# A change to a kernel

A Trainium2 kernel in raw Bass. Each change is traced through the code before it is run; then its result is given, and at the end why.

## The inputs

From the reference program:

~~~python
D_MODEL = 1024
BATCH = 1
SEQ = 1024
DEPTH = 1
N_HEADS = 8
N_KV_HEADS = 2
HEAD_DIM = 64
ATTN_WIDTH = N_HEADS * HEAD_DIM
CONV_CH = D_MODEL - ATTN_WIDTH
N_IDX_HEADS = 8
IDX_DIM = 64
TOPK_MAX = 256
CONV_K = 31
D_FF = 4 * D_MODEL
ROPE_THETA = 500000.0
Q_BLOCK = 128
EPS = 1e-6
SPLITS = (ATTN_WIDTH, N_KV_HEADS * HEAD_DIM, N_KV_HEADS * HEAD_DIM,
          N_IDX_HEADS * IDX_DIM, IDX_DIM, N_IDX_HEADS, 2 * CONV_CH)
D_IN = ATTN_WIDTH + 4 * N_KV_HEADS * HEAD_DIM // 2 + N_IDX_HEADS * IDX_DIM + IDX_DIM + N_IDX_HEADS + 2 * CONV_CH
CHUNK = 64
MIX_WIDTH = D_MODEL
POOL_WIDTH = D_MODEL // 2
POOL_GROUPS = 4
POOL_GROUP_DIM = POOL_WIDTH // POOL_GROUPS
POOL_WINDOWS = (2, 4, 8, 16)
GDN_WIDTH = MIX_WIDTH - POOL_WIDTH
GDN_HEADS = 4
GDN_HEAD_DIM = GDN_WIDTH // GDN_HEADS
CONV_WIDTH = 4
D_FF_2 = 4 * D_MODEL
IN_WIDTH = POOL_WIDTH + 4 * GDN_WIDTH + 2 * GDN_HEADS
_drawn_inputs = setup_inputs
def setup_inputs(seed=0):
    out = dict(first_inputs(seed))
    for name, value in second_inputs(seed + 1).items():
        if name != "x":
            out[name + "_2"] = value
    return out
def setup_inputs(seed=0):
    import zlib
    import numpy as np
    out = dict(_drawn_inputs(seed))
    spreads = {}
    factors = {'b_ada': 3.071,
     'g_mix': 8.0,
     'conv_b': 30.944,
     'conv_norm_g': 23.09,
     'conv_norm_b': 43.07,
     'g_mlp': 5.419,
     'norm_mix_2': 3.5,
     'gdn_norm_2': 22.654,
     'norm_mlp_2': 11.621,
     'norm_final_2': 7.854,
     'pool_scale_2': 3.428}
    for name, (base, spread) in spreads.items():
        noise = np.random.default_rng([zlib.crc32(name.encode()), seed]).standard_normal(out[name].shape)
        drawn = base * np.exp(spread * noise) if base else spread * noise
        out[name] = __import__('jax').numpy.asarray(drawn.astype(out[name].dtype))
    for name, factor in factors.items():
        out[name] = (out[name] * factor).astype(out[name].dtype)
    return out
~~~

## The kernel

This version passes the check below. Parts that the changes do not touch are left out, as marked.

~~~python
from contextlib import ExitStack
import numpy as np
import concourse.bass as bass
from concourse import mybir
ALU = mybir.AluOpType
ACT = mybir.ActivationFunctionType
AX = mybir.AxisListType
F32 = mybir.dt.float32
F32R = mybir.dt.float32r
I32 = mybir.dt.int32
P = 128
S = 1024
D = 1024
NT = S // P
NK = D // P
HALF = 512
DFF = 4 * D
EPS = 1e-6
NH, NKV, HD = 8, 2, 64
# ... lines 20 to 22 left out
ROT = HD // 4
HROT = ROT // 2
# ... lines 25 to 39 left out
IDX_TILES = [t for t in range(NT) if (t + 1) * P > TOPK]
# ... lines 41 to 45 left out
VEC = {}
# ... lines 47 to 50 left out
    VEC[_name] = (_n, _n + _rows)
    _n += _rows
NVEC = _n
def build(nc, a, out):
    with ExitStack() as ctx:
        sems = {}
        def sem(name):
            if name not in sems:
                sems[name] = ctx.enter_context(nc.semaphore(name))
            return sems[name]
        BASE = 16512
        AX_, ARAW, AWHI, AWLO, AH, AU, AC = (BASE + 1024 * n for n in (0, 32, 48, 64, 80, 144, 176))
        def at(name, shape, dt, offset):
            return nc.alloc_sbuf_tensor_at(name, shape, dt, offset=offset).ap()
        K1 = 1024
        x = at("x", [P, NT, D], F32, AX_)
        raw = at("raw", [P, 4, 1024], F32, ARAW)
        w_hi = at("w_hi", [P, 4, 1024], F32R, AWHI)
        w_lo = at("w_lo", [P, 4, 1024], F32R, AWLO)
        h_hi = at("h_hi", [P, NK, S], F32R, AH)
        h_lo = at("h_lo", [P, NK, S], F32R, AH + 32 * K1)
        xn = at("xn", [P, NT, D], F32, AU)
        h_f = at("h_f", [P, NK, S], F32, AH + 32 * K1)
# ... lines 74 to 107 left out
        ident = small("ident", [P, P])
        ones = small("ones", [P, P])
        vec = small("vec", [P, P])
        cw = small("cw", [P, P])
        cw2 = small("cw2", [P, TAPS * 12])
        mod = small("mod", [P, 6 * NK])
        csil = small("csil", [P, NK])
        eps = small("eps", [P, 1])
        zero = small("zero", [P, 1])
        scl = small("scl", [P, 2, NK])
# ... lines 118 to 120 left out
        cosv = small("cosv", [P, NT, HROT])
# ... lines 122 to 144 left out
        AD = off[0]
        tmp2 = at("tmp2", [P, 2, HALF], F32, AD)
# ... lines 147 to 159 left out
        junk = at("junk", [P, 2, D], F32, AD + 4 * K1)
# ... lines 161 to 171 stand in the diff
        zc = at("zc", [P, GH, S], F32, AU + 16 * K1)
# ... lines 173 to 183 left out
        for i, base in enumerate((AH, AH + 32 * K1, AWHI)):
# ... lines 185 to 187 left out
        ps = nc.alloc_psum_tensor("ps", [P, 8, HALF], F32).ap()
        def v3(ap, n):
            return ap.rearrange("p (n m) -> p n m", n=n)
        def vcol(name, i=0):
            return vec[:, VEC[name][0] + i:VEC[name][0] + i + 1]
        def vcols(name):
            return vec[:, VEC[name][0]:VEC[name][1]]
        def kp(name):
# ... lines 196 to 203 stand in the diff
            if kind == "tm":
# ... lines 205 to 209 left out
            else:
                c0 = COL_CU + (j % 2) * CONV_CH + (j // 2) * P
                cu_slot[j] = len(used)
# ... lines 213 to 234 stand in the diff
        assert len(used) == W_FIRST
        raw_in = [sem(f"raw_in{r}") for r in range(4)]
# ... lines 237 to 255 left out
        PAIRED = [("x", 0), ("x", 1), ("z", 0), ("x", 2), ("z", 1), ("x", 3), ("z", 2), ("z", 3)]
# ... lines 257 to 263 stand in the diff
            ch_read.append({"pool": ("pool_u", c + 1), "qkv": ("taps", 3 * (c + 1)), "z": ("z_silu", c + 1)}[kind])
            ch_free.append({"pool": ("pm_out", c + 1), "qkv": ("l2_done", c + 1) if c < 2 * GH else ("conv_silu", c + 1),
# ... lines 266 to 268 left out
        SETS = 3
# ... lines 270 to 309 left out
        PER_CU = len(INDEX) // len(INDEX_CU)
# ... lines 311 to 321 left out
        LN_BANK = (1, 7)
# ... lines 323 to 331 stand in the diff
                n = NH * t + i
                MICRO.append(("scores", t, i))
                if 1 <= t < NT - 1 and i == 4:
                    MICRO.append(("split_q", t + 1, 0))
# ... lines 336 to 343 stand in the diff
                    MICRO.append(("wsplit", WSPLIT_SLOTS[n], 0))
                MICRO.append(("exp", t, i))
                MICRO += [(kind, half, 0) for kind, half in LN_SLOTS.get(n, [])]
                if n:
                    MICRO.append(("values",) + last)
                for ti, at_slots in TOPK_SLOTS.items():
# ... lines 350 to 357 stand in the diff
                if t and i == 1:
                    MICRO.append(("out", t - 1, 0))
# ... lines 360 to 368 left out
        for kind, t, i in MICRO:
            if kind == "scores":
                unit_of[kind, t, i] = len(units)
                units.append(("masked", NH * t + i + 1))
# ... lines 373 to 379 stand in the diff
                    tp_of[t, i, g] = len(tp_free)
                    n_out += 1
# ... lines 382 to 386 left out
            if kind == "out":
# ... lines 388 to 390 left out
                tp_count.append(n_full)
            if kind == "gate":
# ... lines 393 to 402 stand in the diff
        block = ctx.enter_context(nc.Block())
        @block.sync
        def _(sp):
            n = 0
# ... lines 407 to 413 stand in the diff
                with sp.Fori(0, GROUPS) as g:
                    for s in range(8):
                        sp.wait_ge(sem("split_done"), g * 8 + (freed0 + s - 3))
                        if s < 4:
                            dst = v3(raw[:, s, :], NK)
                            src = up[:, :, bass.ds(g * 512 + s * P, P)]
                        else:
                            j, kk = (s - 4) // 2, s % 2
                            dst = v3(raw[:, s - 4, :], 2)
                            src = down[:, :, bass.ds(g * 4 + 2 * kk, 2), j * HALF:(j + 1) * HALF].rearrange("l p k n -> (l p) k n")
                        sp.dma_start(dst, src).then_inc(raw_in[s % 4], 16)
# ... lines 425 to 439 left out
        def _(pool):
# ... lines 441 to 476 left out
            for n, (kind, _, (n1, n2)) in enumerate(slots):
# ... lines 478 to 496 left out
                if m == M_OUT:
# ... lines 498 to 501 left out
                                    ALU.subtract).then_inc(sem("pool_step"), 1)
# ... lines 503 to 510 stand in the diff
                                pool.wait_ge(sem("score_full"), unit_of["scores", t - 2, NH - 1] + 1)
                            g.tensor_tensor(q_hi[:, t % 2], qT[:, :, tok], zero.unsqueeze(2).to_broadcast([P, 4, P]),
                                            ALU.add).then_inc(sem("q_hi"), 1)
# ... lines 514 to 516 left out
                        if kind == "conv":
                            for d, (unit, tap, taps) in enumerate(DIAGS):
                                if t <= CONV_K * unit + tap < i:
# ... lines 520 to 524 left out
                                    for dst, col in zip((diag_hi, diag_lo), cols):
                                        g.tensor_tensor(dst[:, d % 2, 0:taps, :],
# ... lines 527 to 532 stand in the diff
                    split(m, n, n1 * n2)
                m += 1
            def mlp(k, n0, m0, before):
                def slot(g, s):
                    r = s % 4
                    pool.wait_ge(raw_in[r], g * 32 + (16 * (n0 // 4) + 16 * (s // 4 + 1)))
                    g_.tensor_tensor(w_hi[:, r, :], raw[:, r, :], zero.to_broadcast([P, 1024]),
                                     ALU.add).then_inc(sem("w_hi_done"), 1)
                    pool.wait_ge(sem("w_hi_done"), g * 8 + (m0 + s + 1))
# ... lines 542 to 640 left out
                        pool.wait_ge(prep_sem("mm", t), prep_count("mm", t, "turn"))
                        pool.wait_ge(prep_sem("pool", t), prep_count("pool", t, "t0"))
                    else:
                        pool.wait_ge(prep_sem("mm", t), prep_count("mm", t, f"z{l - 1}"))
# ... lines 645 to 651 left out
        def _(act):
# ... lines 653 to 668 left out
            s.activation(sinv, angt[:, 0], ACT.Sin).then_inc(sem("sines"), 1)
            s.activation(angt[:, 1], angt[:, 0], ACT.Sin, scale=0.5).then_inc(sem("sines"), 1)
# ... lines 671 to 683 left out
            def paired_stats(half, i, src_wait):
# ... lines 685 to 692 left out
                if PAIRED[i] == ("z", 3):
# ... lines 694 to 707 stand in the diff
                act.wait_ge(sem("norm_turned"), 2 * NK * k + u + 1)
# ... lines 709 to 717 stand in the diff
                s.activation(pr_qi[:, t, 0:IDX_N], ps[:, t, 0:IDX_N], ACT.Copy).then_inc(sem("tm_out0"), 1)
            for t in range(NT):
                act.wait_ge(sem("tm_full"), NT + t + 1)
                s.activation(pr_qi[:, t, IDX_N:NH * HD], ps[:, t, 0:KI_AT], ACT.Copy).then_inc(sem("tm_out1"), 1)
# ... lines 722 to 728 left out
            def turn(n0, hi, whole):
                for n in range(n0, n0 + 10):
                    act.wait_ge(sem("pr_tp"), n + 1)
                    s.activation(turned(n), ps[:, 4 + n % 4, :], ACT.Copy).then_inc(sem("pr_turned"), 1)
# ... lines 733 to 735 left out
            def relu_step(n):
# ... lines 737 to 741 left out
                s.activation(relu[:, n % 2, 0:w], ps[:, 4 + 2 * (n % 2):6 + 2 * (n % 2), :]
                             .rearrange("p a b -> p (a b)")[:, 0:w], ACT.Relu,
                             scale=HD ** -0.5).then_inc(sem("relu_done"), 1)
# ... lines 745 to 757 left out
            for t in range(NT):
# ... lines 759 to 761 left out
                s.activation(pr_q[:, t, :].rearrange("p (j h d) -> p h j d", h=2, d=HD),
                             ps[:, t, :].rearrange("p (h j d) -> p h j d", h=2, d=HD),
                             ACT.Copy).then_inc(sem("tm_outq"), 1)
            for t in range(NT):
                act.wait_ge(sem("tm_full"), 3 * NT + t + 1)
                s.activation(pr_k[:, t, :], ps[:, t, 0:P], ACT.Copy).then_inc(sem("tm_outk"), 1)
# ... lines 768 to 773 stand in the diff
                s.activation(glu_hi[:, NCC - 1 - c, :], glu[:, NCC - 1 - c, :], ACT.Copy).then_inc(sem("rounded"), 1)
            for kind, t, i in MICRO:
                w = (t + 1) * P
                cols = slice(t * HALF, (t + 1) * HALF)
                if kind == "turn":
                    n = NH * t + i
                    for g in range(t // 4 + 1):
# ... lines 781 to 785 left out
                        s.activation(probT[:, n % 2, 4 * g:4 * g + nb, :], ps[:, 4 + u % 2, 0:nb * P]
                                     .rearrange("p (b q) -> p b q", q=P), ACT.Copy).then_inc(sem("tp_out"), 1)
                if kind == "exp":
# ... lines 789 to 791 left out
                    if i == 0 and t >= 2:
# ... lines 793 to 798 stand in the diff
                    s.activation(h_hi[:, 0:4, t * P:(t + 1) * P], ps[:, 4 + u % 2, :].rearrange("p (c q) -> p c q", q=P),
                                 ACT.Copy).then_inc(sem("attn_hi"), 1)
                if kind == "conv":
                    for unit in range(2 * NCC):
                        if t < CONV_K * (unit + 1) <= i:
                            act.wait_ge(sem("tap_used"), CONV_K * (unit + 1))
                            c, half = unit % NCC, unit // NCC
                            s.activation(conv[:, c, half * HALF:(half + 1) * HALF], ps[:, 7, :], ACT.Identity,
                                         bias=vcol("conv_b", c)).then_inc(sem("conv_out"), 1)
# ... lines 808 to 813 left out
                if kind == "ln_scale":
# ... lines 815 to 817 left out
                    s.activation(tmp2[:, 1, :], ps[:, LN_BANK[t], :], ACT.Sqrt, scale=1.0 / CONV_CH,
                                 bias=eps).then_inc(sem("ln_sd"), 1)
# ... lines 820 to 829 left out
                    act.wait_ge(sem("gate_mm"), 2 * t + i + 1)
# ... lines 831 to 896 left out
            def aux_out(i):
# ... lines 898 to 903 left out
                if kind == "qkv" and c < 2 * GH:
                    act.wait_ge(sem("l2_mm"), c + 1)
                    s.activation(y, both, ACT.Sqrt, scale=float(GD) if c < GH else 1.0,
                                 bias=eps2 if c < GH else eps).then_inc(sem("l2_sd"), 1)
            for i in range(len(CH2) + 1):
                if i < len(CH2):
# ... lines 910 to 918 left out
                    if kind == "qkv":
                        s.activation(y, pair(i), ACT.Copy,
                                     scale=cw2[:, 3 * 12 + c:3 * 12 + c + 1]).then_inc(sem("tap0"), 1)
# ... lines 922 to 956 left out
                    act.wait_ge(prep_sem("mm", t), prep_count("mm", t, f"z{l}"))
# ... lines 958 to 961 left out
                    act.wait_ge(prep_sem("mm", t), prep_count("mm", t, "val"))
                    s.activation(b["val"], x1, ACT.Copy).then_inc(prep_sem("act", t), 1)
                    act.wait_ge(prep_sem("mm", t), prep_count("mm", t, "kct"))
# ... lines 965 to 993 left out
        def _(dve):
            v = nc.vector
            chain = [0]
            def link(ins):
                chain[0] += 1
                ins.then_inc(sem("dve_step"), 1)
                dve.wait_ge(sem("dve_step"), chain[0])
# ... lines 1001 to 1010 left out
            dve.wait_ge(sem("rows_in"), 16 * (len(VEC) + 3))
# ... lines 1012 to 1014 left out
            dve.wait_ge(sem("pool_mem"), 3 + HROT)
# ... lines 1016 to 1023 left out
            c3 = 2 * np.pi - c1 - c2
            for cc in (c1, c2, c3):
# ... lines 1026 to 1044 stand in the diff
                link(v.reciprocal(rs[:, ts], sd[:, ts]))
                link(v.tensor_scalar(ss[:, ts], ss[:, ts], EPS, D * EPS * EPS, ALU.mult, ALU.add))
                dve.wait_ge(sem("norm_ss"), paired_ss("z", 4 * half + 3))
                v.tensor_tensor(ss2[:, ts], ss2[:, ts], ss[:, ts], ALU.add).then_inc(sem("norm_v"), 1)
# ... lines 1049 to 1052 left out
            def norm_rest(k, u):
                c, half = u % NK, u // NK
                cols = slice(half * HALF, (half + 1) * HALF)
                dve.wait_ge(sem("norm_f"), 2 * NK * k + u + 1)
# ... lines 1057 to 1072 stand in the diff
                    v.tensor_copy(pr_ki[:, t, r * HD:(r + 1) * HD], ps[:, t, KI_AT:KI_AT + HD]).then_inc(sem("tm_out2"), 1)
                v.tensor_scalar(wi[:, t, :], ps[:, t, WI_AT:WI_AT + NH], NH ** -0.5, None,
# ... lines 1075 to 1150 left out
            rest(1, k_lo, kT, k_hi)
# ... lines 1152 to 1158 stand in the diff
                if kind == "scores":
                    bias = cmask[:, 2 * P - w:2 * P] if t < IDX_TILES[0] else score[t]
# ... lines 1161 to 1166 left out
                    v.tensor_tensor_reduce(prob[:, n % 2, 0:w],
                                           ps[:, 2 * (u % 2):2 * (u % 2) + 2, :]
                                           .rearrange("p a b -> p (a b)")[:, 0:w], bias, 1.0, -3.4e38,
                                           ALU.add, ALU.max, smax[:, h:h + 1]).then_inc(sem("masked"), 1)
# ... lines 1171 to 1185 left out
                if kind == "out":
                    u = tp_of[t, "o"]
                    dve.wait_ge(sem("attn_hi"), t + 1)
# ... lines 1189 to 1206 stand in the diff
                        v.scalar_tensor_tensor(conv[:, c, cols], ps[:, LN_BANK[t], :], -1.0 / CONV_CH, conv[:, c, cols],
                                               ALU.mult, ALU.add).then_inc(sem("ln_cent"), 1)
                if kind == "ln_scale":
# ... lines 1210 to 1214 left out
                    for c in range(NCC):
                        dve.wait_ge(sem("ln_scaled"), NCC * t + c + 1)
                        v.tensor_scalar(conv[:, c, cols], conv[:, c, cols], vcol("conv_norm_g", c),
                                        vcol("conv_norm_b", c), ALU.mult, ALU.add).then_inc(sem("ln_aff"), 1)
                if kind == "ln_silu":
                    for c in range(NCC):
# ... lines 1221 to 1233 stand in the diff
                        v.tensor_tensor(h_lo[:, 4 + c, cols], conv[:, c, cols], h_hi[:, 4 + c, cols].bitcast(F32),
                                        ALU.subtract).then_inc(sem("conv_lo"), 1)
            def mixed1(n):
# ... lines 1237 to 1245 left out
                v.tensor_tensor(tmp2[:, n % 2, :], ps[:, n % 8, :], gate1[:, cols], ALU.mult).then_inc(sem("gated"), 1)
                dve.wait_ge(sem("gated"), n + 1)
                v.tensor_tensor(x[:, t, cols], x[:, t, cols], tmp2[:, n % 2, :], ALU.add).then_inc(sem("x_mixed"), 1)
# ... lines 1249 to 1396 left out
                        dve.wait_ge(prep_sem("mm", t - SETS), prep_count("mm", t - SETS, "kct"))
                    v.tensor_tensor(b["z"], hb(tri), tb(gs["g"][:, t, :]), ALU.mult).then_inc(prep_sem("dve", t), 1)
                if kind == "head_a":
                    dve.wait_ge(prep_sem("mm", t), prep_count("mm", t, "gb"))
# ... lines 1401 to 1405 left out
                    dve.wait_ge(prep_sem("mm", t), prep_count("mm", t, "gram"))
# ... lines 1407 to 1411 left out
                    dve.wait_ge(prep_sem("mm", t), prep_count("mm", t, "kq"))
# ... lines 1413 to 1416 left out
                    dve.wait_ge(prep_sem("mm", t), prep_count("mm", t, "turn"))
                    v.tensor_tensor(b["u"], hb(ident), x1, ALU.subtract).then_inc(prep_sem("dve", t), 1)
                if kind == "level_tu":
                    dve.wait_ge(prep_sem("mm", t), prep_count("mm", t, f"u{l}"))
# ... lines 1421 to 1426 left out
                    dve.wait_ge(prep_sem("mm", t), prep_count("mm", t, "ktp"))
# ... lines 1428 to 1431 left out
                    dve.wait_ge(prep_sem("mm", t), prep_count("mm", t, "vtp"))
# ... lines 1433 to 1488 left out
        def _(pe):
            mm = nc.tensor.matmul
            pe.wait_ge(sem("ident_ready"), 2)
            pe.wait_ge(sem("rows_in"), 16 * (len(VEC) + 3))
            nc.tensor.transpose(ps[:, 0, 0:NVEC], rowsv[0:NVEC, 0, :], ident[0:NVEC, 0:NVEC])
            n = CONV_K * NCC
            nc.tensor.transpose(ps[:, 1, 0:n], rowsv[0:n, 1, :], ident[0:n, 0:n])
            n = TAPS * 12
# ... lines 1497 to 1511 stand in the diff
                    pe.wait_ge(sem("norm_xn"), NT * k + 4 * half + 4)
# ... lines 1513 to 1515 left out
                last.then_inc(sem("norm_turned"), 1)
            def turn_again(k, u0):
                for u in range(u0, u0 + 4):
                    pe.wait_ge(sem("norm_hi"), 2 * NK * k + u - 4 + 1)
                    norm_turn(k, u)
            def cm(m, half, bank, after, full, norm_k=None):
                r = m % 4
                cols = slice(half * HALF, (half + 1) * HALF)
                for k in range(NK):
                    if norm_k is not None:
                        pe.wait_ge(sem("norm_lo"), 2 * NK * norm_k + NK * half + k + 1)
# ... lines 1527 to 1534 left out
            def tm(m, t, k0, width, hi, lo, start, stop, bank=None):
# ... lines 1536 to 1538 left out
                for k in range(2):
                    wh, wl = (w[:, r, 0:2 * width].rearrange("p (k n) -> p k n", k=2)[:, k, :] for w in (w_hi, w_lo))
                    mm(o, hi[:, k0 + k, tok], wh, start=(start and k == 0), stop=False)
                    mm(o, hi[:, k0 + k, tok], wl, start=False, stop=False)
# ... lines 1543 to 1561 stand in the diff
                            pe.wait_ge(sem("glu_ready"), 6)
                        if kk == 0 and j == 2 and t == NT // 2:
# ... lines 1564 to 1571 left out
            def cu(i, after=None):
                c, part = i // 2, i % 2
# ... lines 1574 to 1612 left out
            def index_in(i):
                n0 = PER_CU * (i - 2)
# ... lines 1615 to 1642 left out
            for kind, t, i in MICRO:
# ... lines 1644 to 1683 left out
                if kind == "conv":
                    for k in range(t, i):
# ... lines 1686 to 1697 left out
                        src = slice(PAD + half * HALF + lo - tap, PAD + (half + 1) * HALF - tap)
                        mm(o, diag_hi[:, n % 2, d, :], glu_hi[:, gc, src], start=(tap == 0), stop=False)
# ... lines 1700 to 1711 stand in the diff
                        last = mm(ps[:, LN_BANK[t], :], ones, conv[:, c, t * HALF:(t + 1) * HALF], start=(c == 0),
                                  stop=(c == NCC - 1))
                    last.then_inc(sem("ln_mean"), 1)
                if kind == "ln_sum":
                    pe.wait_ge(sem("ln_cent"), NCC * (t + 1))
                    for c in range(NCC):
                        pe.wait_ge(sem("ln_sq"), NCC * t + c + 1)
                        mm(ps[:, LN_BANK[t], :], ones, squares[:, c, :], start=(c == 0),
                           stop=(c == NCC - 1)).then_inc(sem("ln_summed"), 1)
# ... lines 1721 to 1729 stand in the diff
                    last = tm(M_OUT + t, i, 2 * t, HALF, h_hi, h_lo, t == 0, False)
# ... lines 1731 to 1762 left out
            def mlp(k, m0, evicted, evicted_all, after_last):
# ... lines 1764 to 1783 left out
                base = 2 * NK * nk
                pe.wait_ge(sem("norm_hi"), base + NK)
# ... lines 1786 to 1794 left out
                    pe.wait_ge(sem("norm_hi"), base + NK + 4 + s + 1)
# ... lines 1796 to 1829 left out
                    pe.wait_ge(sem("norm_hi"), 4 * NK + 4 + 2 * i + 1)
# ... lines 1831 to 1833 left out
            pe.wait_ge(sem("norm_hi"), 5 * NK)
# ... lines 1835 to 1839 left out
            pe.wait_ge(sem("norm_hi"), 6 * NK)
            for i in range(len(CH2) + 1):            pe.wait_ge(sem("norm_lo"), 6 * NK)
# ... lines 1842 to 1886 left out
                    last.then_inc(prep_sem("mm", t), 1)
# ... lines 1888 to 1896 left out
                       stop=True).then_inc(prep_sem("mm", t), 1)
# ... lines 1898 to 1914 left out
                    turns(x0, kc[:, :, tok]).then_inc(prep_sem("mm", t), 1)
                    pe.wait_ge(prep_sem("dve", t), prep_count("dve", t, "u5"))
                    turns(x1, vc[:, :, tok]).then_inc(prep_sem("mm", t), 1)
# ... lines 1918 to 1971 left out
~~~

## The check

Each version is built for the chip and then run in the instruction-level simulator with its race detector on. The run must end, and the outputs must be finite and agree with the reference within bounds. A version can fail by a data race, a semaphore race, a deadlock, NaN or inf, wrong values, a read of memory that it has not written, or a refusal by the build. The simulator fills memory that was never written with NaN and refuses most reads of bytes that still belong to an earlier tile. The race detector takes semaphore waits and drains, with what follows from them, as order. Queue order serves between TensorE's matmuls and transposes, except in the row-tile case below; on another engine it does not order a compute instruction's write after an earlier compute instruction's read, whatever the distance. It also counts as data races, when nothing orders them, two engines on one PSUM bank and 32-partition quadrant, reads included; two matmuls from different row tiles of one tiling mode into one bank and quadrant; and two Pool instructions in which different Q7 cores both read or both write the same 16 partitions, the cores being counted from each operand's start partition. A wait on an engine's compute instruction covers its earlier compute instructions. Most reads of SBUF or PSUM bytes last written under another tensor's name are refused, padding included.

## Change 1, to the kernel above

~~~diff
--- before.py
+++ after.py
@@ -161,11 +161,13 @@
         rowsv = at("rowsv", [P, 3, P], F32, AD)
         rowsi = at("rowsi", [NT, P], I32, AD + 2 * K1)
         rowsp = at("rowsp", [NT, P], F32, AD + 3 * K1)
-        angt = at("angt", [P, 4, NT, HROT], F32, AD + 4 * K1)
+        angt = at("angt", [P, 4, NT, HROT], F32, AD + 20 * K1)
         gate2 = at("gate2", [P, D], F32, AD + 12 * K1)
         gate1 = at("gate1", [P, D], F32, AD + 16 * K1)
         frow = at("frow", [P, D], F32, AD + 20 * K1)
-        gdiag = at("gdiag", [P, NK, P], F32, AX_ + 28 * K1)
+        mod_sum = at("mod_sum", [P, 2, D], F32, AD + 12 * K1)
+        gate_sum = [at("gate_sum1", [P, D], F32, AWHI), at("gate_sum2", [P, D], F32, AWLO)]
+        mlp_sum = [at("shift_sum", [P, D], F32, AWHI + 4 * K1), at("scale_sum", [P, D], F32, AWLO + 4 * K1)]
         qc = at("qc", [P, GH, S], F32, AX_)
         kc = at("kc", [P, GH, S], F32, AX_ + 16 * K1)
         vc = at("vc", [P, GH, S], F32, AU)
@@ -196,8 +198,9 @@
             return a[name].rearrange("l (k p) n -> (l p) k n", p=P) if len(a[name].shape) == 3 else a[name]
         w_ada, w_in, w_out = kp("w_ada"), kp("w_in"), kp("w_out")
         slots = []
-        for j in range(2 * NK):
-            slots.append(("ada", w_ada[:, :, j * P:(j + 1) * P], (NK, P)))
+        for part in range(2):
+            for k in range(NK):
+                slots.append(("ada0", w_ada[:, k, part * D:(part + 1) * D], (1, D)))
         IN_ORDER = [("tm", 0), ("tm", 1)] + [("cu", i) for i in range(6)] + [("tm", 2), ("tm", 3), ("cu", 6), ("cu", 7)]
         tm_slot, cu_slot, used = {}, {}, []
         for kind, j in IN_ORDER:
@@ -213,22 +216,26 @@
                 slots.append(("w", w_in[:, :, c0:c0 + P], (NK, P)))
                 used.append(("cm_full", 2 * j + 2))
         M_OUT = len(used)
-        for j in range(2 * NK, 6 * NK):
-            slots.append(("ada", w_ada[:, :, j * P:(j + 1) * P], (NK, P)))
+        for part in range(2, 6):
+            for k in range(NK):
+                slots.append(("ada", w_ada[:, k, part * D:(part + 1) * D], (1, D)))
         for j in (0, 1, 0, 1):
             for kk in range(4):
                 slots.append(("w", w_out[:, 2 * kk:2 * kk + 2, j * HALF:(j + 1) * HALF], (2, HALF)))
         N_FIRST = len(slots)
         assert N_FIRST % 4 == 0
-        nw = nada = 0
+        nw = nada = nada0 = 0
         freed = []
         for kind, _, _ in slots:
             if kind == "w":
                 nw += 1
                 freed.append(("split_done", nw))
+            elif kind == "ada0":
+                nada0 += 1
+                freed.append(("ada0_sum", nada0))
             else:
                 nada += 1
-                freed.append(("ada_done", nada))
+                freed.append(("ada_sum", nada))
         W_FIRST = nw
         for n in range(4):
             used += [("wo_part", 3 * n + kk + 1) for kk in range(3)] + [("wo_full", 4 * (n + 1))]
@@ -257,7 +264,7 @@
         def paired_ss(kind, t):
             return SS_BASE[2] + NT * (t // 4) + PAIRED.index((kind, t % 4)) + 1
         TURN_BANK = {k: [(c % 4) + 4 * half for half in range(2) for c in range(NK)] for k in (1, 3)}
-        TURN_BANK[0] = [u % 8 for u in range(2 * NK)]
+        TURN_BANK[0] = [4 + u % 4 for u in range(2 * NK)]
         TURN_BANK[2] = [c % 4 for c in range(NK)] + [(7, 1, 3, 5)[c % 4] for c in range(NK)]
         ch_read, ch_free = [], []
         for kind, c in CH2:
@@ -323,9 +330,10 @@
         LN_SLOTS = {26: [("ln_mean", 0)], 27: [("ln_square", 0)], 28: [("ln_sum", 0)], 29: [("ln_scale", 0)],
                     30: [("ln_gate", 0)], 31: [("ln_silu", 0)],
                     62: [("ln_mean", 1), ("ln_square", 1)], 63: [("ln_sum", 1), ("ln_scale", 1)]}
-        GATE_SLOTS = {57: [("gdiag", 0, 0)], 58: [("gate", 0, 0), ("gate", 0, 1)],
-                      59: [("gdiag", 1, 0)], 60: [("gate", 1, 0), ("gate", 1, 1)]}
-        WSPLIT_SLOTS = {48: 0, 52: 1}
+        N_ADA = 4 * NK
+        ADA_SLOTS = {8 * i // 5: i for i in range(N_ADA)}
+        GATE_SLOTS = {43: [("modsum", 0, 0)], 57: [("gate", 0, 0), ("gate", 0, 1)], 58: [("gate", 1, 0), ("gate", 1, 1)]}
+        WSPLIT_SLOTS = {60: 0, 62: 1}
         MICRO = [("split_q", 0, 0), ("split_q", 1, 0)]
         for t in range(NT):
             for i in range(NH):
@@ -336,8 +344,6 @@
                 last = (t, i - 1) if i else (t - 1, NH - 1)
                 if n:
                     MICRO.append(("turn",) + last)
-                if n < 4 * NK:
-                    MICRO.append(("ada", n, n + 1))
                 if taps_by(n + 1) > taps_by(n):
                     MICRO.append(("conv", taps_by(n), taps_by(n + 1)))
                 if n in WSPLIT_SLOTS:
@@ -350,8 +356,6 @@
                     if n in at_slots:
                         done, of = n - at_slots[0], len(at_slots)
                         MICRO += [("topk", ti, r) for r in range(ROUNDS * done // of, ROUNDS * (done + 1) // of)]
-                if n < 4 * NK:
-                    MICRO.append(("ada_out", n, n + 1))
                 MICRO += GATE_SLOTS.get(n, [])
                 if n and i == 0:
                     MICRO.append(("divide", t - 1, 0))
@@ -373,7 +377,7 @@
         tp_of, tp_free = {}, []
         tp_count = []
         tp_last, tp_outs = [], []
-        n_full = n_out = n_ada = 0
+        n_full = n_out = 0
         for kind, t, i in MICRO:
             if kind == "turn":
                 for g in range(t // 4 + 1):
@@ -393,10 +397,9 @@
                 tp_of["gate", t, i] = len(tp_free)
                 tp_free.append(("gate_out", 2 * t + i + 1))
                 tp_count.append(n_full)
-            if kind == "ada":
-                tp_of["ada", t] = len(tp_free)
-                n_ada += 1
-                tp_free.append(("mod_out", n_ada))
+            if kind == "modsum":
+                tp_of["modsum"] = len(tp_free)
+                tp_free.append(("scale_ready", 2))
                 tp_count.append(n_full)
         HEADS = [j + 4 * half for j in range(4) for half in range(2)]
         x_mid = nc.dram_tensor("x_mid", [NT, P, D], F32, kind="Internal").ap()
@@ -407,7 +410,9 @@
             for kind, src, (n1, n2) in slots:
                 if n >= 4:
                     sp.wait_ge(sem(freed[n - 4][0]), freed[n - 4][1])
-                dst = raw[:, n % 4, 0:n1 * n2].rearrange("p (k n) -> p k n", k=n1)
+                dst = raw[:, n % 4, 0:n1 * n2]
+                if n1 > 1:
+                    dst = dst.rearrange("p (k n) -> p k n", k=n1)
                 sp.dma_start(dst, src).then_inc(raw_in[n % 4], 16)
                 n += 1
             def mlp(k, n0, freed0, up, down):
@@ -503,8 +508,23 @@
                     pool.wait_ge(sem("pool_step"), 19 + 2)
                     pool.wait_ge(sem("cm_full"), 4 * NCC)
                     pool.wait_ge(sem("pr_tp"), 20)
+                    for acc in gate_sum:
+                        g.memset(acc, 0.0).then_inc(sem("gate_zero"), 1)
                     for kind, t, i in MICRO:
                         tok = slice(t * P, (t + 1) * P)
+                        if kind == "ada":
+                            part, k = t // NK, t % NK
+                            acc = (gate_sum[0], mlp_sum[0], mlp_sum[1], gate_sum[1])[part]
+                            r = (2 * NK + M_OUT + t) % 4
+                            pool.wait_ge(sem("ada_prod"), t + 1)
+                            if k:
+                                pool.wait_ge(sem("ada_sum"), t)
+                            elif part in (0, 3):
+                                pool.wait_ge(sem("gate_bias"), 32)
+                            if k or part in (0, 3):
+                                g.tensor_tensor(acc, acc, raw[:, r, :], ALU.add).then_inc(sem("ada_sum"), 1)
+                            else:
+                                g.tensor_copy(acc, raw[:, r, :]).then_inc(sem("ada_sum"), 1)
                         if kind == "split_q":
                             pool.wait_ge(sem("pr_turned"), 16 if t < NT // 2 else 20)
                             if t >= 2:
@@ -527,6 +547,8 @@
                                                         ident.unsqueeze(1).to_broadcast([P, taps, P]), col,
                                                         ALU.mult).then_inc(sem("diag_ready"), 1)
                         if kind == "wsplit":
+                            pool.wait_ge(sem("gate_mm"), 4)
+                            pool.wait_ge(sem("scale_ready"), 2)
                             split(M_OUT + t, n + t, 2 * HALF)
                     pool.wait_ge(sem("pv_done"), NH * NT)
                 if m not in (M_OUT, M_OUT + 1):
@@ -694,14 +716,18 @@
                     act.wait_ge(sem("norm_v"), half + 1)
                     s.activation(sd[:, t - 3:t + 1], ss2[:, t - 3:t + 1], ACT.Sqrt, scale=1.0 / D,
                                  bias=zero).then_inc(sem("norm_sd"), 1)
+            def keep(half):
+                for u in range(NK * half, NK * (half + 1)):
+                    act.wait_ge(sem("norm_turned"), u + 1)
+                    s.activation(h_f[:, u % NK, half * HALF:(half + 1) * HALF], ps[:, TURN_BANK[0][u], :],
+                                 ACT.Copy).then_inc(sem("xn_kept"), 1)
             def norm0(scale, bias):
                 for u in range(2 * NK):
-                    c = u % NK
-                    act.wait_ge(sem("norm_turned"), u + 1)
-                    if u >= 2:
-                        act.wait_ge(sem("norm_lo"), u - 1)
-                    s.activation(tmp2[:, u % 2, :], ps[:, u % 8, :], ACT.Identity, scale=scale(c),
-                                 bias=bias(c)).then_inc(sem("norm_f"), 1)
+                    c, cols = u // 2, slice((u % 2) * HALF, (u % 2 + 1) * HALF)
+                    f = h_f[:, c, cols]
+                    s.activation(h_hi[:, c, cols], f, ACT.Identity, scale=scale(c), bias=bias(c)).then_inc(sem("norm_hi"), 1)
+                    act.wait_ge(sem("norm_hi"), u + 1)
+                    s.activation(f, f, ACT.Identity, scale=scale(c), bias=bias(c)).then_inc(sem("norm_f"), 1)
             def norm_unit(k, u, scale, bias):
                 c, half = u % NK, u // NK
                 cols = slice(half * HALF, (half + 1) * HALF)
@@ -709,9 +735,11 @@
                 src = ps[:, TURN_BANK[k][u], :]
                 s.activation(h_f[:, c, cols], src, ACT.Identity, scale=scale(c), bias=bias(c)).then_inc(sem("norm_f"), 1)
                 s.activation(h_hi[:, c, cols], src, ACT.Identity, scale=scale(c), bias=bias(c)).then_inc(sem("norm_hi"), 1)
-            act.wait_ge(sem("scale_ready"), 1)
             for half in range(2):
                 stats(0, half, lambda e, t: e.wait_ge(sem(f"x_in{t // 4}"), 64))
+                keep(half)
+            act.wait_ge(sem("xn_kept"), 2 * NK)
+            act.wait_ge(sem("scale_ready"), 1)
             norm0(lambda c: scl[:, 0, c:c + 1], lambda c: mod[:, c:c + 1])
             for t in range(NT):
                 act.wait_ge(sem("tm_full"), t + 1)
@@ -768,6 +796,9 @@
                 s.activation(vtok[:, t, :], ps[:, t, P:2 * P], ACT.Copy).then_inc(sem("tm_outk"), 1)
             sigmoids(3)
             turn(10, k_hi, kT)
+            act.wait_ge(sem("gate_zero"), 2)
+            for acc, part in zip(gate_sum, (2, 5)):
+                act.dma_start(acc[0:1, :], a["b_ada"][:, part * D:(part + 1) * D]).then_inc(sem("gate_bias"), 16)
             act.wait_ge(sem("cm_full"), 4 * NCC)
             for c in range(NCC):
                 act.wait_ge(sem("glu_ready"), 2 * NCC + 1)
@@ -793,6 +824,11 @@
                         act.wait_ge(sem("o_ready"), t - 1)
                     s.activation(prob[:, n % 2, 0:w], prob[:, n % 2, 0:w], ACT.Exp, scale=HD ** -0.5,
                                  bias=snm[:, h:h + 1], accum_out=ssum[:, t % 2, h:h + 1]).then_inc(sem("exp_done"), 1)
+                if kind == "ada":
+                    n = 2 * NK + M_OUT + t
+                    act.wait_ge(raw_in[n % 4], 16 * (n // 4 + 1))
+                    s.activation(raw[:, n % 4, :], raw[:, n % 4, :], ACT.Copy,
+                                 scale=csil[:, t % NK:t % NK + 1]).then_inc(sem("ada_prod"), 1)
                 if kind == "out":
                     u = tp_of[t, "o"]
                     act.wait_ge(sem("tp_full"), tp_count[u])
@@ -1026,19 +1062,33 @@
                 link(v.scalar_tensor_tensor(angt[:, 0], angt[:, 1], -cc, angt[:, 0], ALU.mult, ALU.add))
             v.tensor_scalar(angt[:, 0], angt[:, 0], 3.1415925, -3.1415925, ALU.min,
                             ALU.max).then_inc(sem("angle_ready"), 1)
-            dve.wait_ge(sem("sines"), 2)
-            link(v.tensor_tensor(cosv, angt[:, 1], angt[:, 1], ALU.mult))
-            link(v.tensor_scalar(cosv, cosv, -2.0, 1.0, ALU.mult, ALU.add))
-            dve.wait_ge(sem("ada_done"), 2 * NK)
-            link(v.tensor_tensor(mod[:, 0:2 * NK], ps[:, 4, 0:2 * NK], vec[:, VEC["b_ada"][0]:VEC["b_ada"][0] + 2 * NK], ALU.add))
-            v.scalar_tensor_tensor(scl[:, 0, :], mod[:, NK:2 * NK], 1.0, vcols("g_mix"), ALU.add,
-                                   ALU.mult).then_inc(sem("scale_ready"), 1)
             def inverse(q, half):
                 ts = slice(4 * half, 4 * half + 4)
                 dve.wait_ge(sem("norm_sd"), SD_BASE[q] + half + 1)
                 link(v.reciprocal(rs[:, ts], sd[:, ts]))
                 for t in range(4 * half, 4 * half + 4):
                     v.tensor_scalar(xn[:, t, :], x[:, t, :], rs[:, t:t + 1], None, ALU.mult).then_inc(sem("norm_xn"), 1)
+            def ada0(n0, n1):
+                for n in range(n0, n1):
+                    part, k = n // NK, n % NK
+                    dve.wait_ge(raw_in[n % 4], 16 * (n // 4 + 1))
+                    if k:
+                        dve.wait_ge(sem("ada0_sum"), n)
+                        v.scalar_tensor_tensor(mod_sum[:, part, :], raw[:, n % 4, :], csil[:, k:k + 1], mod_sum[:, part, :],
+                                               ALU.mult, ALU.add).then_inc(sem("ada0_sum"), 1)
+                    else:
+                        v.tensor_scalar(mod_sum[:, part, :], raw[:, n % 4, :], csil[:, k:k + 1], None,
+                                        ALU.mult).then_inc(sem("ada0_sum"), 1)
+            dve.wait_ge(sem("csil_ready"), 1)
+            ada0(0, 4)
+            inverse(0, 0)
+            ada0(4, 10)
+            inverse(0, 1)
+            ada0(10, 16)
+            dve.wait_ge(sem("mod_mm"), 1)
+            link(v.tensor_tensor(mod[:, 0:2 * NK], ps[:, 3, 0:2 * NK], vec[:, VEC["b_ada"][0]:VEC["b_ada"][0] + 2 * NK], ALU.add))
+            v.scalar_tensor_tensor(scl[:, 0, :], mod[:, NK:2 * NK], 1.0, vcols("g_mix"), ALU.add,
+                                   ALU.mult).then_inc(sem("scale_ready"), 1)
             def paired_inverse(half):
                 ts = slice(4 * half, 4 * half + 4)
                 dve.wait_ge(sem("norm_sd"), SD_BASE[2] + 2 * half + 1)
@@ -1057,16 +1107,14 @@
                 dve.wait_ge(sem("norm_hi"), 2 * NK * k + u + 1)
                 v.tensor_tensor(h_lo[:, c, cols], h_f[:, c, cols], h_hi[:, c, cols].bitcast(F32),
                                 ALU.subtract).then_inc(sem("norm_lo"), 1)
-            for half in range(2):
-                inverse(0, half)
             for u in range(2 * NK):
-                c, half = u % NK, u // NK
-                cols = slice(half * HALF, (half + 1) * HALF)
+                c, cols = u // 2, slice((u % 2) * HALF, (u % 2 + 1) * HALF)
                 dve.wait_ge(sem("norm_f"), u + 1)
-                v.tensor_copy(h_hi[:, c, cols], tmp2[:, u % 2, :]).then_inc(sem("norm_hi"), 1)
-                dve.wait_ge(sem("norm_hi"), u + 1)
-                v.tensor_tensor(h_lo[:, c, cols], tmp2[:, u % 2, :], h_hi[:, c, cols].bitcast(F32),
+                v.tensor_tensor(h_lo[:, c, cols], h_f[:, c, cols], h_hi[:, c, cols].bitcast(F32),
                                 ALU.subtract).then_inc(sem("norm_lo"), 1)
+            dve.wait_ge(sem("sines"), 2)
+            link(v.tensor_tensor(cosv, angt[:, 1], angt[:, 1], ALU.mult))
+            link(v.tensor_scalar(cosv, cosv, -2.0, 1.0, ALU.mult, ALU.add))
             for t in range(NT):
                 dve.wait_ge(sem("tm_out1"), t + 1)
                 for r in range(2):
@@ -1152,7 +1200,6 @@
             for c in range(NCC):
                 gc = NCC - 1 - c
                 rest(2 + c, glu_lo[:, gc, :], glu[:, gc, :], glu_hi[:, gc, :])
-            nmod = 0
             for kind, t, i in MICRO:
                 w = (t + 1) * P
                 cols = slice(t * HALF, (t + 1) * HALF)
@@ -1189,18 +1236,13 @@
                     v.tensor_tensor(h_lo[:, 0:4, t * P:(t + 1) * P], v3(ps[:, 4 + u % 2, :], 4),
                                     h_hi[:, 0:4, t * P:(t + 1) * P].bitcast(F32),
                                     ALU.subtract).then_inc(sem("attn_lo"), 1)
-                if kind == "ada_out":
-                    u = tp_of["ada", t]
-                    m0 = 2 * NK + t
-                    dve.wait_ge(sem("ada_done"), 2 * NK + i)
-                    v.tensor_tensor(mod[:, m0:2 * NK + i], ps[:, 4 + u % 2, 0:i - t],
-                                    vec[:, VEC["b_ada"][0] + m0:VEC["b_ada"][0] + 2 * NK + i],
-                                    ALU.add).then_inc(sem("mod_out"), 1)
-                    nmod += 1
-                    if i == 4 * NK:
-                        dve.wait_ge(sem("mod_out"), nmod)
-                        v.scalar_tensor_tensor(scl[:, 1, :], mod[:, 4 * NK:5 * NK], 1.0, vcols("g_mlp"), ALU.add,
-                                               ALU.mult).then_inc(sem("scale_ready"), 1)
+                if kind == "modsum":
+                    dve.wait_ge(sem("mod_mm"), 2)
+                    m0 = VEC["b_ada"][0]
+                    link(v.tensor_tensor(mod[:, 3 * NK:5 * NK], ps[:, 4 + tp_of["modsum"] % 2, 0:2 * NK],
+                                         vec[:, m0 + 3 * NK:m0 + 5 * NK], ALU.add))
+                    v.scalar_tensor_tensor(scl[:, 1, :], mod[:, 4 * NK:5 * NK], 1.0, vcols("g_mlp"), ALU.add,
+                                           ALU.mult).then_inc(sem("scale_ready"), 1)
                 if kind == "ln_mean":
                     dve.wait_ge(sem("ln_mean"), t + 1)
                     for c in range(NCC):
@@ -1221,13 +1263,6 @@
                         dve.wait_ge(sem("ln_sig"), NCC * t + c + 1)
                         v.tensor_tensor(conv[:, c, cols], conv[:, c, cols], squares[:, c, :],
                                         ALU.mult).then_inc(sem("ln_silu"), 1)
-                if kind == "gdiag":
-                    base = (2 * NK, 5 * NK)[t]
-                    for c in range(NK):
-                        if t:
-                            dve.wait_ge(sem("gate_mm"), 1 + c // 4)
-                        v.tensor_scalar(gdiag[:, c, :], ident, mod[:, base + c:base + c + 1], None,
-                                        ALU.mult).then_inc(sem("gdiag_ready"), 1)
                 if kind == "ln_lo":
                     for c in range(NCC):
                         dve.wait_ge(sem("conv_hi"), NCC * t + c + 1)
@@ -1497,15 +1532,12 @@
             nc.tensor.transpose(ps[:, 2, 0:n], rowsv[0:n, 2, :], ident[0:n, 0:n]).then_inc(sem("rows_tp"), 1)
             pe.wait_ge(sem("rowsp_ready"), 1)
             nc.tensor.transpose(ps[:, 3, 0:NT], rowsp, ident[0:NT, 0:NT]).then_inc(sem("rows_tp"), 1)
-            def ada(n, j, out_col):
-                pe.wait_ge(raw_in[n % 4], 16 * (n // 4 + 1))
-                wt = v3(raw[:, n % 4, :], NK)
-                for k in range(NK):
-                    last = mm(out_col, wt[:, k, :], csil[:, k:k + 1], start=(k == 0), stop=(k == NK - 1))
-                last.then_inc(sem("ada_done"), 1)
-            pe.wait_ge(sem("csil_ready"), 1)
-            for j in range(2 * NK):
-                ada(j, j, ps[:, 4, j:j + 1])
+            def mod_cols(o, sums):
+                for part in range(2):
+                    for c in range(NK):
+                        last = mm(o[:, NK * part + c:NK * part + c + 1], sums[part][:, c * P:(c + 1) * P], ones[:, 0:1],
+                                  start=True, stop=True)
+                last.then_inc(sem("mod_mm"), 1)
             def norm_turn(k, u):
                 c, half = u % NK, u // NK
                 if c == 0:
@@ -1543,19 +1575,19 @@
                     last = mm(o, lo[:, k0 + k, tok], wh, start=False, stop=(stop and k == 1))
                 return last
             for u in range(2 * NK):
-                if u >= 8:
-                    pe.wait_ge(sem("norm_f"), u - 7)
+                if u >= 4:
+                    pe.wait_ge(sem("xn_kept"), u - 3)
                 norm_turn(0, u)
+            pe.wait_ge(sem("ada0_sum"), 2 * NK)
+            mod_cols(ps[:, 3, :], [mod_sum[:, part, :] for part in range(2)])
             def tm_in(j):
                 width = TM_COLS[j][1]
                 for kk in range(4):
                     m = tm_slot[j] + kk
                     pe.wait_ge(sem("split_done"), m + 1)
                     for t in range(NT):
-                        if j == 0 and t % 4 == 0:
-                            pe.wait_ge(sem("norm_lo"), NK * (t // 4) + 2 * kk + 2)
-                            if kk == 0:
-                                pe.wait_ge(sem("norm_f"), 2 * NK)
+                        if j == 0 and t == 0:
+                            pe.wait_ge(sem("norm_lo"), 4 * kk + 4)
                         if kk == 0 and j == 1:
                             pe.wait_ge(sem("tm_out0"), t + 1)
                         if kk == 0 and j == 2 and t == 0:
@@ -1700,12 +1732,11 @@
                         mm(o, diag_hi[:, n % 2, d, :], glu_lo[:, gc, src], start=False, stop=False)
                         mm(o, diag_lo[:, n % 2, d, :], glu_hi[:, gc, src], start=False,
                            stop=(tap == CONV_K - 1)).then_inc(sem("tap_used"), 1)
-                if kind == "ada":
-                    u = tp_of["ada", t]
-                    if u >= 2:
-                        pe.wait_ge(sem(tp_free[u - 2][0]), tp_free[u - 2][1])
-                    for j in range(t, i):
-                        ada(2 * NK + M_OUT + j, j, ps[:, 4 + u % 2, j - t:j - t + 1])
+                if kind == "modsum":
+                    u = tp_of["modsum"]
+                    pe.wait_ge(sem(tp_free[u - 2][0]), tp_free[u - 2][1])
+                    pe.wait_ge(sem("ada_sum"), 3 * NK)
+                    mod_cols(ps[:, 4 + u % 2, :], mlp_sum)
                 if kind == "ln_mean":
                     pe.wait_ge(sem("conv_out"), NCC * (t + 1))
                     for c in range(NCC):
@@ -1721,9 +1752,8 @@
                 if kind == "gate":
                     u = tp_of["gate", t, i]
                     pe.wait_ge(sem(tp_free[u - 2][0]), tp_free[u - 2][1])
-                    pe.wait_ge(sem("gdiag_ready"), NK * (t + 1))
-                    mm(ps[:, 4 + u % 2, :], ones, gdiag[:, 4 * i:4 * i + 4, :].rearrange("p a b -> p (a b)"),
-                       start=True, stop=True).then_inc(sem("gate_mm"), 1)
+                    pe.wait_ge(sem("ada_sum"), N_ADA if t else NK)
+                    mm(ps[:, 4 + u % 2, :], ones, gate_sum[t][:, i * HALF:(i + 1) * HALF], start=True, stop=True).then_inc(sem("gate_mm"), 1)
                 if kind == "mixed":
                     pe.wait_ge(sem("split_done"), M_OUT + t + 1)
                     pe.wait_ge(sem("attn_lo"), i + 1)
~~~

### Trace

**Step 1. The hunks in diff order.**
- 161: `angt` moves to AD+20K; `gdiag` goes; `mod_sum` (AD+12K, 8 KiB), `gate_sum` (AWHI, AWLO) and `mlp_sum` (each +4K) arrive.
- 196 and 213: 16 `ada0` slots and 32 `ada` slots of [P,1024]; freed by `ada0_sum` and `ada_sum`, no longer `ada_done`.
- 257: `TURN_BANK[0]` becomes banks 4 to 7.
- 323: `N_ADA`, `ADA_SLOTS`, new `GATE_SLOTS`, new `WSPLIT_SLOTS`.
- 336 and 350: the appends of `ada` and `ada_out` to `MICRO` are removed.
- 373 and 393: turn-bank bookkeeping for `modsum` replaces that of `ada`.
- 407: DMA destination for n1 == 1.
- 503 and 527: Pool memsets `gate_sum`, sums in `kind == "ada"`, and waits in `wsplit`.
- 694, 709, 768, 793: ACT gets `keep`, a new `norm0`, the bias DMAs and `ada` products.
- 1026, 1057: DVE gets `ada0`; `h_lo` comes from `h_f`; `cosv` moves later.
- 1152, 1189, 1221: DVE gets `modsum`; `ada_out` and `gdiag` go.
- 1497, 1543, 1700, 1721: PE gets `mod_cols`, new waits, `modsum` and gates from `gate_sum`.

**Step 2. The first 16 slots.** Slot n=0 goes into raw 0 with shape [P,1024], matching `w_ada[:, k, part*D:(part+1)*D]`. SP's slot 4 waits for `ada0_sum` 1. DVE n=0 waits for `raw_in[0]` 16, writes `mod_sum[:,0]` and increments to 1. At n=1 it waits for 1 before accumulating. At n=8, k=0 starts part 1; n=15 waits for 15 and gives 16. Raw reuse is ordered by those same increments. The two [P,1] scalars and fp32 SBUF operands are legal on VectorE.

**Step 3. Can `ada0`, `keep` and `inverse` block one another?** DVE does n=0..3, then `inverse(0, 0)`, which needs ACT's first statistics only. PE turns u=0..3, then waits for `xn_kept` 1 at u=4; ACT's `keep(0)` copies unit by unit as `norm_turned` rises. At u=8 PE needs `xn_kept` 5 and the second half of xn. ACT leaves `keep(0)` at 8 turns, does `stats(0, 1)`, and DVE's `inverse(0, 1)` follows. The last turn, u=15, waits for 12. No circle. Then PE waits for `ada0_sum` 16, fills bank 3, DVE reads it after `mod_mm` 1 and raises `scale_ready`. ACT waits for that before `norm0`, so this start-up drains.

**Step 4. In-place use of `h_f` and `h_lo`.** Both begin at AH+32K. ACT writes `h_f` in `keep`, waits for `xn_kept` 16, writes `h_hi` for u, waits for `norm_hi` u+1, then overwrites f. DVE waits for `norm_f` u+1, which also covers ACT's earlier `h_hi`, and writes `h_lo` over the same elements. For kk=0, PE needs channels 0 and 1, units 0..3: `pe.wait_ge(sem("norm_lo"), 4 * kk + 4)` gives 4. At kk=3 it gives 16. Banks 4 to 7 were read by `keep` before any `norm_f`, so that wait also orders their reuse. Bank 3's reader precedes `scale_ready`, hence also `norm_lo`.

**Step 5. Moved scratch.** `angt` is 4·8·8·4 = 1024 bytes, at AD+20K, past `mod_sum`'s end at AD+20K exactly. It no longer shares bytes with `junk` (AD+4K to 12K), so delaying `cosv` does not meet the statistics. How Pool's loop tells `ada0` from `w` is in left-out lines 478 onward; that is not decided here.

**Step 6. Gate accumulators.** Pool memsets both after `cm_full` 4·NCC; ACT waits for `gate_zero` 2, then issues two DMAs, together 32 on `gate_bias`. Pool's first gate sum would wait for all 32, so partial completion counts cannot pass it. The DMA writes row 0 of the accumulator under the same name. The ones-matmul over partitions then adds the bias once.

**Step 7. Who puts `ada` into `MICRO`?** Pool, ACT and the freed list all depend on `kind == "ada"`. The old producer was
`if n < 4 * NK: MICRO.append(("ada", n, n + 1))`, and it is removed. The new table is `ADA_SLOTS = {8 * i // 5: i for i in range(N_ADA)}`: keys 0, 1, 3, 4, 6, ..., 49, all distinct, 32 entries. Is it read anywhere? The hunk at 336 only deletes two lines; the hunk at 350 only deletes two lines. Printed lines between them append `turn`, `conv`, `wsplit`, `exp`, the LN kinds, `values` and `topk`. `MICRO += GATE_SLOTS.get(n, [])` brings `modsum` and `gate`, no `ada`. A left-out line is unchanged from the earlier version, where the name `ADA_SLOTS` did not exist, so it cannot read it. The hunk offsets (+8 going in at 336, +6 at 350) also leave no room for an insertion. The table is dead, and `MICRO` contains no `ada` entry.

**Step 8. Following that by hand.** ACT's `ada_prod` increment sits in its `kind == "ada"` branch: never executed, value 0. Pool's `ada_sum` increment sits likewise: value 0 for ever. SP loads the first four `ada` slots once their raw slots are split, then for the fifth waits on `freed` = ("ada_sum", 1). It stops there, so the w_out slots are never loaded. PE walks `MICRO`; at n=43 it meets `modsum` and runs `pe.wait_ge(sem("ada_sum"), 3 * NK)`, needing 24 with 0 present. DVE then waits for `mod_mm` 2, of which only 1 has come. Pool's `wsplit` at n=60 waits for `gate_mm` 4, which needs PE's gates at 57 and 58. ACT stops at its wait for PE's next transposes. Every engine ends parked.

**Step 9. Does something else stop it earlier?** Bank bookkeeping: `tp_of["modsum"]` is assigned, and its free entry ("scale_ready", 2) agrees with DVE's increments 1 and 2. No line still uses `tp_of["ada", t]`, so construction raises no key error. Micro steps 0 to 42 touch banks as their own waits direct, with `ada`'s turns removed consistently on both the list and the engines. `mod_cols` takes fp32 stationary columns with a [P,1] moving operand and writes [128,1] per column, legal for PE.

**Step 10. Weighing.** The missing `ada` entries stop the program on every schedule: `ada_sum` stays 0 while SP wants 1 and PE wants 24. No earlier printed access is left unordered. Only Pool's unseen test of the slot kind stays open, and it would not rescue the sums. The forecast is a hang, with the wait on `ada_sum` at its root.

Verdict before the run: it deadlocks (chance of passing: 3 in 100).

### Result

The version deadlocked.

~~~text
DeadlockException: Deadlock detected!
simulate(): machine quiescent with 54 timeline(s) still parked — deadlock:
  core 0 I-10508: parked on SemWait { wait: SyncWait { sync_type: semaphore, id: 106, ant_name: Some("ada_sum"), wait_mode: sem_ge_imm, wait_value: Some(24), wait_reg: None }, receive_overhead_ns: 29 }
  core 0 I-1084: parked on SemWait { wait: SyncWait { sync_type: semaphore, id: 129, ant_name: Some("tap_used"), wait_mode: sem_ge_imm, wait_value: Some(189), wait_reg: None }, receive_overhead_ns: 35 }
[cut]
~~~

## Trying a fix

Step 7 found it: `MICRO` never receives `ada`. The first parked wait, `ada_sum` 24, is PE's `3 * NK` at `modsum`, n=43; the `tap_used` 189 wait likely belongs to diagonal reuse in left-out lines. The slot loop must read `ADA_SLOTS`, where `ada` formerly stood.

~~~diff
--- before.py
+++ after.py
@@ -345,4 +345,6 @@
                 if n:
                     MICRO.append(("turn",) + last)
+                if n in ADA_SLOTS:
+                    MICRO.append(("ada", ADA_SLOTS[n], 0))
                 if taps_by(n + 1) > taps_by(n):
                     MICRO.append(("conv", taps_by(n), taps_by(n + 1)))
~~~

All 32 entries now appear at n=0 to 49. The 24th falls at n=36, before `modsum` at 43, and the 32nd at 49, before the gates at 57 and 58. ACT multiplies, Pool adds and SP refills along one chain without a circle. The remaining risk is that these branches run for the first time: a byte overlap with a left-out tensor or a wrong gate sum could show. The printed counts and indices agree, so passing is more likely. Chance of passing: 82 in 100.

The patched version passed the check.

The run confirms that the append is enough, with the other lines of the change kept; the patched version was not run on a chip. It cures the fault: the products and sums are now computed. It adds no wait beyond those that the change wrote in its own `ada` branches, and gives up no part of the change. The line before `MICRO += GATE_SLOTS.get(n, [])` is another place for the append, also ahead of `modsum`. Giving the `tap_used` wait to diagonal reuse was a guess at left-out lines.

## Why change 1 failed

The rule comes from the code: a wait for a count cannot end when the only branch that could bring the semaphore to that count is never traced. Before the change, `if n < 4 * NK:` appended one `ada` entry for each of the 32 slots, so each engine's branch had its entry. The Trainium skill's page "Debugging Trainium Hangs" lists unsatisfiable semaphore waits as a cause of hangs, so a chip would hang too (not run).

The trace in hindsight. Step 7 decided the case and step 8 carried it to the waits. The recount agrees with both: 32 distinct keys from 0 to 49, and `xn_kept` waits of 1, 5 and 12 in step 3.

Step 8 is false in one detail: Pool does not get as far as `wsplit` at n = 60 and its wait for `gate_mm` 4. At n = 52 its `split_q` entry for t = 7 waits for `unit_of["scores", t - 2, NH - 1] + 1` on `score_full`, the scores of n = 47, and PE stands at n = 43. The reported wait on `tap_used` may stop Pool earlier still, which rests on left-out lines.

Step 5 left open how Pool's loop treats `ada0`. The patched version passes without touching those lines, which settles it for the simulator. Step 7's claim about unprinted lines rested on the name `ADA_SLOTS` being new, a sound inference.

To carry over. When a change moves work from one schedule rule to a new slot table, check that a line reads the table and emits the entry kind. Then count the increments that kind provides before each wait that needs them.
